# A change to a kernel

A Trainium2 kernel in Tile. Each change is traced through the code before it is run; then its result is given, and at the end why.

## The inputs

From the reference program:

~~~python
D_MODEL = 1024
BATCH = 1
SEQ = 512
DEPTH = 1
DEC_BATCH = 8
DEC_SEQ = 4
PAST_LEN = 4096
PAGE_SIZE = 128
SSD_INNER = D_MODEL
SSD_HEAD_DIM = 64
SSD_HEADS = SSD_INNER // SSD_HEAD_DIM
SSD_GROUPS = 2
SSD_STATE = 64
SSD_CONV = 4
SSD_CONV_CH = SSD_INNER + 2 * SSD_GROUPS * SSD_STATE
MLSTM_INNER = D_MODEL
MLSTM_HEADS = 4
MLSTM_HEAD_DIM = MLSTM_INNER // MLSTM_HEADS
CHUNK = 128
D_FF = ((8 * D_MODEL // 3 + 255) // 256) * 256
FFN_CONV = 3
IN_SPLITS = (SSD_INNER, SSD_CONV_CH, SSD_HEADS, MLSTM_INNER, MLSTM_INNER, MLSTM_INNER,
             2 * MLSTM_HEADS, MLSTM_INNER, 2 * D_MODEL)
N_IN = SSD_INNER + SSD_CONV_CH + SSD_HEADS + 4 * MLSTM_INNER + 2 * MLSTM_HEADS + 2 * D_MODEL
ALPHA = (2 * DEPTH) ** 0.25
BETA = (8 * DEPTH) ** -0.25
EPS = 1e-5
kernel_name = "hybrid_ssd_mlstm_convffn_step"
_first_inputs = setup_inputs
_narrow_inputs = setup_inputs
~~~

The reference program's inputs, by name, type and shape:

~~~text
x_prompt: float32 [1, 512, 1024]
x_sample: float32 [8, 4, 1024]
state_ssd: float32 [1, 8, 16, 64, 64]
state_ssd_conv: float32 [1, 8, 3, 1280]
state_mlstm_c: float32 [1, 8, 4, 256, 256]
state_mlstm_n: float32 [1, 8, 4, 256]
state_mlstm_m: float32 [1, 8, 4]
state_ffn_conv: float32 [1, 8, 2, 5632]
w_in: float32 [1, 1024, 8472]
ssd_conv_w: float32 [1, 4, 1280]
ssd_conv_b: float32 [1, 1280]
ssd_dt_bias: float32 [1, 16]
ssd_a_log: float32 [1, 16]
ssd_d: float32 [1, 16]
ssd_norm_w: float32 [1, 1024]
mlstm_gate_b: float32 [1, 8]
mlstm_norm_w: float32 [1, 1024]
w_branch_a: float32 [1, 1024, 1024]
w_branch_b: float32 [1, 1024, 1024]
w_out: float32 [1, 1024, 1024]
ln1_g: float32 [1, 1024]
ln1_b: float32 [1, 1024]
ffn_w_up: float32 [1, 1024, 5632]
ffn_conv_w: float32 [1, 3, 5632]
ffn_conv_b: float32 [1, 5632]
ffn_w_down: float32 [1, 2816, 1024]
ln2_g: float32 [1, 1024]
ln2_b: float32 [1, 1024]
~~~

## The kernel

This version passes the check below. Parts that the changes do not touch are left out, as marked.

~~~python
from contextlib import ExitStack, contextmanager
import concourse.bass as bass
import concourse.tile as tile
from concourse import mybir
from concourse._compat import with_exitstack
F32 = mybir.dt.float32
F32R = mybir.dt.float32r
BF16 = mybir.dt.bfloat16
AF = mybir.ActivationFunctionType
ALU = mybir.AluOpType
PSUM = bass.MemoryType.PSUM
T = 544
TP = 512
HF = ((0, 272), (272, 544))
NB = 8
DFF = 2816
NF = DFF // 128
ALPHA = 2.0 ** 0.25
EPS = 1e-5
BIG = 2.0 ** 100
_P = {}
_n = 0
for _name, _w in (
    ("rb", 1), ("cw", 40), ("cb", 10), ("dd", 8), ("nw", 8), ("mw", 8),
    ("g1", 8), ("b1", 8), ("g2", 8), ("b2", 8), ("fw", 132), ("fb", 44),
    ("arow", 1), ("m0", 8),
):
    _P[_name] = (_n, _n + _w)
    _n += _w
NPRM = _n
_C = {}
_n = 0
for _name, _w in (
    ("ident", 128), ("tri", 128), ("tri32", 32), ("mean", 128), ("ones", 128), ("bm", 8),
    ("bmq", 256), ("sgn", 1), ("sela", 16), ("selm", 4), ("selg", 128), ("m8", 8), ("g2", 2),
    ("rg", 64),
):
    _C[_name] = (_n, _n + _w)
    _n += _w
NCON = _n
@with_exitstack
def hybrid_step(ctx: ExitStack, tc: tile.TileContext, h):
    nc = tc.nc
    V, S, G, PE = nc.vector, nc.scalar, nc.gpsimd, nc.tensor
    con = ctx.enter_context(tc.tile_pool(name="con", bufs=1))
    wp = ctx.enter_context(tc.tile_pool(name="wp", bufs=2))
    kt = ctx.enter_context(tc.tile_pool(name="kt", bufs=1))
    pmm = ctx.enter_context(tc.tile_pool(name="pmm", bufs=4, space=PSUM))
    pms = ctx.enter_context(tc.tile_pool(name="pms", bufs=4, space=PSUM))
    def xt(name, dt=F32R):
        return kt.tile([128, T], dt, tag="x", name=name, bufs=16)
    def yt(shape, name, dt=F32):
        return kt.tile(shape, dt, tag="y", name=name, bufs=32)
    def qt(shape, name, dt=F32):
        return kt.tile(shape, dt, tag="q", name=name, bufs=12)
    def mm_ps(name="mm"):
        return pmm.tile([128, 512], F32, tag="mm", name=name)
    def ps(name="ps"):
        return pms.tile([128, 512], F32, tag="ps", name=name)
    def split(hi, lo, src, scale=None):
        if scale is None:
            S.copy(hi, src)
            V.tensor_sub(lo, src, hi.bitcast(F32))
        else:
            S.activation(hi, src, AF.Copy, scale=scale)
            V.scalar_tensor_tensor(lo, src, scale, hi.bitcast(F32), ALU.mult, ALU.subtract)
    def w_tiles():
        raw = wp.tile([128, 1024], F32, tag="raw", name="wraw", bufs=3)
        wh = wp.tile([128, 1024], F32R, tag="wh", name="wh", bufs=2)
        wl = wp.tile([128, 1024], F32R, tag="wl", name="wl", bufs=2)
        return raw, wh, wl
    side = []
    def aside(pieces, rate=1):
        side.append((pieces, rate))
    def load_w(src, n=1024, share=False):
        with tc.high_priority(offset=1000000):
            out = load_w_(src, n, share)
        for _ in range(side[0][1] if side else 0):
            if next(side[0][0], None) is None:
                side.pop(0)
                break
        return out
    def flush():
        while side:
            for _ in side.pop(0)[0]:
                pass
    @contextmanager
    def behind_weights():
        with tc.issue_after(last_split[0].ins), tc.issue_after(last_split[1].ins):
            yield
    last_split = [None, None]
    def load_w_(src, n, share):
        raw, wh, wl = w_tiles()
        nc.sync.dma_start(out=raw[:, :n], in_=src)
        last_split[0] = S.copy(wh[:, :n], raw[:, :n])
        m = 768 if share else n
        last_split[1] = V.tensor_sub(wl[:, :m], raw[:, :m], wh[:, :m].bitcast(F32))
        if m < n:
            G.tensor_sub(wl[:, m:n], raw[:, m:n], wh[:, m:n].bitcast(F32))
        return wh, wl
    def gemm_k(psl, w0, w1, x, first, last, halves=(0, 1)):
        xh, xl = x
        for p, hf in zip(psl, halves):
            a, b = HF[hf]
            PE.matmul(p[:, :272], w0, xh[:, a:b], start=first, stop=False)
            PE.matmul(p[:, :272], w0, xl[:, a:b], start=False, stop=False)
        for p, hf in zip(psl, halves):
            a, b = HF[hf]
            PE.matmul(p[:, :272], w1, xh[:, a:b], start=False, stop=last)
    def gemm(srcs, X, halves=(0, 1), share=False, bank=None):
        if not isinstance(srcs, list):
            srcs = [(srcs, 8)]
        psl = [(bank or mm_ps)() for _ in halves]
        kk = 0
        for src, nk in srcs:
            wh, wl = load_w(src, nk * 128, share)
            for k in range(nk):
                c = slice(k * 128, k * 128 + 128)
                gemm_k(psl, wh[:, c], wl[:, c], X[kk], kk == 0, kk == len(X) - 1, halves)
                kk += 1
        return psl
    epsc = con.tile([128, 4], F32, name="epsc")
# ... lines 123 to 131 left out
    X = []
    psf = [[mm_ps(), mm_ps()] for _ in range(2)] + [[ps(), ps()] for _ in range(2)]
    prm = con.tile([128, NPRM], F32, name="prm")
    cst = con.tile([128, NCON], F32, name="cst")
# ... lines 136 to 161 left out
    def P(name, i=None, n=1):
        a, b = _P[name]
        return prm[:, a:b] if i is None else prm[:, a + i : a + i + n]
    def C(name):
        a, b = _C[name]
        return cst[:, a:b]
    ident = C("ident")
    sela = con.tile([64, 16], F32R, name="sela")
    V.tensor_copy(sela, C("sela")[0:64])
    selw = con.tile([64, 4], F32R, name="selw")
    V.tensor_copy(selw, C("selm")[0:64])
    selm = con.tile([64, 4], F32R, name="selm")
    V.tensor_scalar(selm, C("selm")[0:64], -1.0, None, ALU.mult)
    identb = con.tile([128, 128], BF16, name="identb")
    V.tensor_copy(identb, ident)
    mneg32 = con.tile([128, 16, 32], BF16, name="mneg32")
    V.memset(mneg32, 0.0)
    V.tensor_scalar(
        mneg32[0:32], C("tri32")[0:32].unsqueeze(1).to_broadcast([32, 16, 32]), BIG, -BIG,
        ALU.mult, ALU.add,
    )
    w1 = h["w1"]
    OFF = dict(z=0, xs=8, q=15, k=23, v=31, o=39, ga=47, gb=55)
    mixp = ExitStack()
    big = mixp.enter_context(tc.tile_pool(name="big", bufs=1))
    work = mixp.enter_context(tc.tile_pool(name="work", bufs=1))
    def w2(shape, name, dt=F32):
        return work.tile(shape, dt, tag="w2", name=name, bufs=5)
    def w4(shape, name, dt=F32):
        return work.tile(shape, dt, tag="w4", name=name, bufs=3)
    def vmt(shape, name, dt=F32):
        return work.tile(shape, dt, tag="vm", name=name, bufs=1)
    def tiny(shape, name, dt=F32):
        return work.tile(shape, dt, tag="tiny", name=name, bufs=6)
    tm = big.tile([128, 5, 128], F32, name="tm")
    mHL = big.tile([64, T], F32R, name="mHL")
    wHL = big.tile([64, T], F32R, name="wHL")
    wcb = big.tile([128, 4, 12], F32, name="wcb")
    wse = big.tile([32, 4], F32, name="wse")
    dend = big.tile([32, 16], F32, name="dend")
    mo = big.tile([36, 9], F32, name="mo")
    smp = big.tile([128, 24, 32], F32, name="smp")
    def hl(dst, src, a):
        n = a.stop - a.start
        G.memset(dst.bitcast(F32), 0.0)
        S.copy(dst[0:n], src[a])
        (V if a.start else G).tensor_sub(dst[32 : 32 + n], src[a], dst[0:n].bitcast(F32))
    R = slice(32, 36)
    def row(n, name):
        return qt([n, T], name)
    rmask = row(36, "rmask")
# ... lines 213 to 222 left out
    S.activation(ea, ea, AF.Exp, scale=-1.0)
# ... lines 224 to 231 left out
    rt = row(128, "rt")
    G.memset(rt, 0.0)
    V.tensor_copy(rt[0:16], sp[0:16])
    arow = tiny([16, 1], "arow")
    S.activation(arow, P("arow")[0:16], AF.Exp)
    dtar = ea
    V.tensor_scalar(dtar[0:16], sp[0:16], arow, -1.0, ALU.mult, ALU.mult)
    acs = row(16, "acs")
    V.tensor_tensor_scan(acs, rmask[0:16], dtar[0:16], 0.0, ALU.mult, ALU.add)
    ecs = row(16, "ecs")
    S.activation(ecs, acs, AF.Exp)
    V.tensor_scalar(rt[64:80], acs, -1.0, None, ALU.mult)
    aHL = qt([64, T], "aHL", F32R)
    hl(aHL, acs, slice(0, 16))
    eHL = qt([64, T], "eHL", F32R)
    hl(eHL, ecs, slice(0, 16))
    lf, bcu, gr = ea, w_, u
    V.tensor_scalar(lf[R], sp[R], -1.0, None, ALU.mult)
    V.tensor_tensor_scan(bcu[R], rmask[R], lf[R], 0.0, ALU.mult, ALU.add)
    V.tensor_copy(gr[R], u[64:68])
    V.tensor_sub(gr[R], gr[R], bcu[R])
    V.tensor_copy(rt[R], gr[R])
    V.tensor_copy(z0[R, 128:512:128], bcu[R, 127:511:128])
    V.memset(z0[R, 512:544:4], -BIG)
# ... lines 256 to 302 left out
    bt = yt([128, T], "bt")
    ct = yt([128, T], "ct")
    xs = [yt([128, T], "xs") for _ in range(8)]
# ... lines 306 to 340 left out
    pw = ps("pw")
# ... lines 342 to 344 left out
    for c in range(4):
        PE.transpose(pt[:, c * 128 : c * 128 + 128], rt[:, c * 128 : c * 128 + 128], ident)
    V.tensor_copy(tm[:, 0:4], pt.rearrange("p (c r) -> p c r", c=4))
    pt = ps("ptm")
    PE.transpose(pt[0:32, 0:128], rt[:, 512:544], ident)
    PE.transpose(pt[0:32, 128:256], ws, ident)
    V.tensor_copy(tm[0:32, 4], pt[0:32, 0:128])
    V.tensor_copy(wse, pt[0:32, 128 + 32 : 128 + 36])
    V.tensor_copy(dend, pt[0:32, 128 : 128 + 16])
    nc.gpsimd.dma_start(out=h["o_sconv"], in_=cvo)
    gps = (slice(0, 64), slice(64, 128))
    SM = slice(512, 544)
    selp = [yt([64, 4, 128], "selp", F32R) for _ in range(2)]
    for q in range(2):
        sr = yt([64, 4, 128], "selr")
        nc.scalar.dma_start(out=sr, in_=h["selp"][:, 4 * q : 4 * q + 4])
        V.tensor_copy(selp[q], sr)
    btok = yt([128, 4, 128], "btok")
    pb = ps("pb")
    for c in range(4):
        PE.transpose(pb[:, c * 128 : c * 128 + 128], bt[:, c * 128 : c * 128 + 128], ident)
    S.copy(btok, pb.rearrange("p (c n) -> p c n", c=4))
    cbm = []
    for g in range(2):
        pb = ps("pb")
        for c in range(4):
            tk = slice(c * 128, c * 128 + 128)
            PE.matmul(pb[:, tk], bt[gps[g], tk], ct[gps[g], tk], start=True, stop=True)
        cb_ = yt([128, 4, 128], "cbm")
        V.tensor_mul(
            cb_, pb.rearrange("p (c n) -> p c n", c=4), C("tri").unsqueeze(1).to_broadcast([128, 4, 128])
        )
        cbm.append(cb_)
    def ssd_pair(j):
        px = ps("px")
        for c in range(4):
            PE.transpose(px[:, c * 128 : c * 128 + 128], xs[j][:, c * 128 : c * 128 + 128], ident)
        xdt = w2([128, 4, 2, 64], "xdt")
        V.tensor_mul(
            xdt, px.rearrange("p (c i e) -> p c i e", c=4, i=2),
            tm[:, 0:4, j:16:8].unsqueeze(3).to_broadcast([128, 4, 2, 64]),
        )
        ld = []
        xdw = w2([128, 4, 2, 64], "xdw")
        for i in range(2):
            hd = 8 * i + j
            pl = ps("pl")
            p3 = pl.rearrange("p (c t) -> p c t", c=4)
            PE.matmul(
                pl, sela[0:48, hd : hd + 1].to_broadcast([48, 128]), aHL[0:48, 0:512],
                start=True, stop=True,
            )
            l_ = yt([128, 4, 128], "ld")
            for c in range(4):
                V.tensor_scalar(l_[:, c], p3[:, c], tm[:, c, 64 + hd : 65 + hd], 0.0, ALU.add, ALU.min)
            S.activation(l_, l_, AF.Exp)
            G.tensor_mul(xdw[:, :, i], xdt[:, :, i], l_[:, :, 127:128].to_broadcast([128, 4, 64]))
            V.tensor_mul(l_, l_, cbm[i])
            ld.append(l_)
        pe_ = ps("pe")
        PE.matmul(pe_, selp[j // 4][0:48, j % 4], eHL[0:48, 0:512], start=True, stop=True)
        ch = yt([128, 512], "ch")
        V.tensor_mul(ch[:, 128:512], pe_[:, 128:512], ct[:, 128:512])
        cd = tiny([128, 4], "cd")
        V.tensor_copy(cd, pe_[:, 127:512:128])
        pst = ps("pst")
        for c in range(4):
            for i in range(2):
                PE.matmul(
                    pst[gps[i], c * 64 : c * 64 + 64], btok[:, c, gps[i]], xdw[:, c, i],
                    start=True, stop=True,
                )
        hv = w2([128, 4, 64], "hv")
        V.tensor_copy(hv[:, 0], pst[:, 0:64])
        for c in range(1, 4):
            V.scalar_tensor_tensor(
                hv[:, c], hv[:, c - 1], cd[:, c : c + 1], pst[:, c * 64 : c * 64 + 64], ALU.mult, ALU.add
            )
        nc.gpsimd.dma_start(out=h["o_hp"][:, j], in_=hv[:, 3])
        py = ps("py")
        for c in range(4):
            tk = slice(c * 128, c * 128 + 128)
            for i in range(2):
                PE.matmul(py[gps[i], tk], xdt[:, c, i], ld[i][:, c], start=True, stop=c == 0)
            if c:
                for i in range(2):
                    PE.matmul(py[gps[i], tk], hv[gps[i], c - 1], ch[gps[i], tk], start=False, stop=True)
        V.scalar_tensor_tensor(xs[j][:, 0:512], xs[j][:, 0:512], P("dd", j), py, ALU.mult, ALU.add)
    for j in range(8):
        ssd_pair(j)
    def ssd_samples():
        h0 = []
        for b in range(8):
            t_ = yt([128, 8, 64], "h0")
            nc.sync.dma_start(out=t_, in_=h["h0"][b])
            h0.append(t_)
        btk = tiny([32, 128], "btk")
        pb0, pb1 = ps("pb0"), ps("pb1")
        PE.transpose(pb0[0:32, 0:128], bt[:, SM], ident)
# ... lines 444 to 446 left out
        cb_ = tiny([32, 2, 32], "cbs")
        for g in range(2):
            V.tensor_mul(cb_[:, g], (pb0, pb1)[g][0:32, 128:160], C("tri32")[0:32])
        xdt = w4([32, 8, 2, 64], "xdts")
        for q in range(2):
            px = ps("px")
            for j in range(4):
                PE.transpose(px[0:32, j * 128 : j * 128 + 128], xs[4 * q + j][:, SM], ident)
            for i in range(2):
                V.tensor_mul(
                    xdt[:, 4 * q : 4 * q + 4, i],
                    px[0:32].rearrange("p (j i e) -> p j i e", j=4, i=2)[:, :, i],
                    tm[0:32, 4, 8 * i + 4 * q : 8 * i + 4 * q + 4].unsqueeze(2).to_broadcast([32, 4, 64]),
                )
        acm = yt([64, 16, 32], "acm", F32R)
        V.tensor_mul(
            acm, aHL[:, SM].bitcast(F32).unsqueeze(1).to_broadcast([64, 16, 32]),
            sela.bitcast(F32).unsqueeze(2).to_broadcast([64, 16, 32]),
        )
        sd = yt([64, 16, 32], "sd", F32R)
        V.tensor_scalar(
            sd, sela.bitcast(F32).unsqueeze(2).to_broadcast([64, 16, 32]), -1.0, None, ALU.mult
        )
        on = yt([64, 128], "on", F32R)
        V.tensor_copy(on, C("ones")[0:64])
        am = yt([64, 128], "am", F32R)
        G.memset(am.bitcast(F32), 0.0)
        V.tensor_copy(am[:, 0:32], aHL[:, SM].bitcast(F32))
        pl = ps("pl")
        p3 = pl.rearrange("p (h t) -> p h t", h=16)
        PE.matmul(p3, on[0:48], acm[0:48], start=True, stop=False)
        PE.matmul(p3, am[0:48], sd[0:48], start=False, stop=False)
        PE.matmul(p3, identb, mneg32, start=False, stop=True)
        ld = yt([32, 16, 32], "lds")
        S.activation(ld, p3[0:32], AF.Exp)
        for g in range(2):
            V.tensor_mul(
                ld[:, 8 * g : 8 * g + 8], ld[:, 8 * g : 8 * g + 8],
                cb_[:, g].unsqueeze(1).to_broadcast([32, 8, 32]),
            )
        xw = w4([128, 2, 8, 64], "xw", F32R)
# ... lines 488 to 536 left out
        pe_ = ps("pe")
# ... lines 538 to 541 left out
        cd = tiny([128, 72], "cds")
        V.tensor_copy(cd, pe_[:, 0:72])
        cde = cd[:, 8:72].rearrange("p (k b) -> p k b", k=8)
        po = ps("po")
        for b in range(8):
# ... lines 547 to 551 left out
            pst = ps("pst")
# ... lines 553 to 559 left out
            nc.gpsimd.dma_start(out=h["o_hs"][b], in_=h0[b])
        yo = yt([128, 8, 64], "yo")
        V.tensor_mul(
            yo, po.rearrange("p (k e) -> p k e", k=8), cd[:, 0:8].unsqueeze(2).to_broadcast([128, 8, 64])
        )
        py = ps("py")
        rg = C("rg").rearrange("p (g t) -> p g t", g=2)
        for j in range(8):
            for i in range(2):
                o = py[gps[i], j * 32 : j * 32 + 32]
                PE.matmul(o, xdt[:, j, i], ld[:, 8 * i + j], start=True, stop=False)
                PE.matmul(o, yo[:, j], rg[:, i], start=False, stop=True)
        for j in range(8):
            V.scalar_tensor_tensor(
                xs[j][:, SM], xs[j][:, SM], P("dd", j), py[:, j * 32 : j * 32 + 32], ALU.mult, ALU.add
            )
    ssd_samples()
    def qkv_head(hd):
        out = []
        for s in range(3):
            for d in range(2):
                j = 2 * hd + d
                psl = gemm(w1[OFF["qkv"[s]] + j], X)
                t_ = qt([128, T], "qkv"[s])
                for p, (a, b) in zip(psl, HF):
                    S.copy(t_[:, a:b], p[:, :272])
                G.tensor_copy(smp[:, 8 * s + j], t_[:, SM])
                out.append(t_)
        return out[0:2], out[2:4], out[4:6]
    heads = [qkv_head(hd) for hd in range(2)]
    sq = yt([128, T], "sqsum")
    Y = []
# ... lines 592 to 605 left out
        split(yh, yl, xs[j], scale=P("nw", j))
        Y.append((yh, yl))
    rsa = big.tile([128, T], F32, name="rsa")
# ... lines 609 to 612 left out
    S.activation(rsa, rsa, AF.Exp, scale=-0.5)
    hmt = []
    def o_gate(js):
        for j in js:
            psl = gemm(w1[OFF["o"] + j], X)
            t_ = yt([128, T], "hmt")
            for p, (a, b) in zip(psl, HF):
                S.activation(t_[:, a:b], p[:, :272], AF.Tanh, scale=0.5)
            V.tensor_scalar(t_, t_, 1.0, P("mw", j), ALU.add, ALU.mult)
            hmt.append(t_)
    def normalise(num, n, tmc, ss, m):
# ... lines 624 to 631 left out
        V.tensor_mul(xx[:n], xx[:n], ss[:n])
        V.tensor_scalar(xx[:n], xx[:n], 1.0 / 256.0, EPS, ALU.mult, ALU.add)
        G.tensor_tensor(xx[:n], xx[:n], epsc[:n, 1:2].to_broadcast([n, m]), ALU.pow)
        V.tensor_mul(rr[:n], rr[:n], xx[:n])
        return rr
    def mlstm_head(hd, q, k, v):
        pwm = ps("pwm")
        p3 = pwm.rearrange("p (c t) -> p c t", c=4)
        PE.matmul(
            pwm, selm[0:36, hd : hd + 1].to_broadcast([36, 128]), mHL[0:36, 0:512], start=True, stop=True
        )
        wt = w2([128, 4, 128], "wt")
        for c in range(4):
            V.tensor_scalar(wt[:, c], p3[:, c], tm[:, c, 32 + hd : 33 + hd], 0.0, ALU.add, ALU.min)
        S.activation(wt, wt, AF.Exp)
        G.tensor_mul(wt, wt, C("tri").unsqueeze(1).to_broadcast([128, 4, 128]))
        pss = ps("pss")
        for c in range(4):
            tk = slice(c * 128, c * 128 + 128)
            for d in range(2):
                PE.matmul(pss[:, tk], k[d][:, tk], q[d][:, tk], start=d == 0, stop=d == 1)
# ... lines 653 to 669 left out
        for z in range(2):
# ... lines 671 to 680 left out
            for c in range(2):
                split(
                    th[:, c], tl[:, c], pk[:, c * 256 : c * 256 + 256], wk[:, 2 * z + c : 2 * z + c + 1]
                )
                kh.append(th[:, c])
                kl.append(tl[:, c])
            if z == 0:
                yield 1
        pw = ps("pw")
        PE.matmul(
            pw, selw[0:36, hd : hd + 1].to_broadcast([36, 128]), wHL[0:36, 0:512], start=True, stop=True
        )
        qp = [None]
        for c in range(1, 4):
            tk = slice(c * 128, c * 128 + 128)
            t_ = yt([128, 2, 2, 128], "qp", F32R)
            for d in range(2):
                V.tensor_mul(q[d][:, tk], q[d][:, tk], pw[:, tk])
                split(t_[:, d, 0], t_[:, d, 1], q[d][:, tk])
            qp.append(t_)
        yield 1
        num = w4([128, 4, 257], "num")
        ss = tiny([128, 4], "ss")
        cm = cp = None
        def product(p, terms):
            for i, ((ah, al), (bh, bl)) in enumerate(terms):
                last = i == len(terms) - 1
                PE.matmul(p, ah, bh, start=i == 0, stop=False)
                PE.matmul(p, ah, bl, start=False, stop=False)
                PE.matmul(p, al, bh, start=False, stop=last)
# ... lines 711 to 748 left out
    def mlstm_samples():
        tmc = tm[0:32, 4]
        pwm = ps("pwm")
        p3 = pwm[:, 0:128].rearrange("p (h t) -> p h t", h=4)
        PE.matmul(p3, identb, mneg32[:, 0:4], start=True, stop=False)
        for hd in range(4):
            PE.matmul(
                p3[:, hd], selm[0:36, hd : hd + 1].to_broadcast([36, 128]), mHL[0:36, SM],
                start=False, stop=hd == 3,
            )
        wt = tiny([32, 4, 32], "wts")
        for hd in range(4):
            S.activation(wt[:, hd], p3[0:32, hd], AF.Exp, bias=tmc[:, 32 + hd : 33 + hd])
        pss = ps("pss")
        for hd in range(4):
# ... lines 764 to 793 left out
        vst = w4([128, 4, 258], "vst", F32R)
        S.copy(vst[0:32], v1)
        S.copy(vst[32:64], v1)
        V.tensor_sub(vst[64:96], v1, vst[0:32].bitcast(F32))
        V.tensor_sub(vst[96:128], v1, vst[0:32].bitcast(F32))
        yield 1
        pw = ps("pw")
        for hd in range(4):
            PE.matmul(
                pw[:, hd * 32 : hd * 32 + 32], selw[0:36, hd : hd + 1].to_broadcast([36, 128]),
                wHL[0:36, SM], start=True, stop=True,
            )
        qs = w2([128, 4, 2, 32], "qs")
        V.tensor_mul(
            qs, smp[:, 0:8].rearrange("p (h d) t -> p h d t", h=4),
            pw[:, 0:128].rearrange("p (h t) -> p h t", h=4).unsqueeze(2).to_broadcast([128, 4, 2, 32]),
        )
        qp = [w2([128, 4, 2, 32], "qp", F32R) for _ in range(2)]
        split(qp[0], qp[1], qs)
        nums = [w2([32, 2, 257], "nums") for _ in range(2)]
        ss = tiny([128, 4], "ss")
        bmq = C("bmq").rearrange("p (b t) -> p b t", b=8)
        for hd in range(4):
# ... lines 817 to 865 left out
        for hd in range(4):
# ... lines 867 to 874 left out
    def branch_a(j):
        pg = gemm(w1[OFF["ga"] + j], X)
        t_ = yt([128, T], "av")
        for p, (a, b) in zip(pg, HF):
            S.activation(t_[:, a:b], p[:, :272], AF.Tanh, scale=0.5)
        V.scalar_tensor_tensor(t_, t_, 1.0, rsa, ALU.add, ALU.mult)
        pa = gemm(h["wa"][j], Y)
        for p, (a, b) in zip(pa, HF):
            V.tensor_mul(t_[:, a:b], t_[:, a:b], p[:, :272])
        av.append(t_)
# ... lines 885 to 887 left out
    for hd in (1, 2):
# ... lines 889 to 897 left out
    def gate_b(j):
        pg = gemm(w1[OFF["gb"] + j], X)
        t_ = qt([128, T], "gb")
        for p, (a, b) in zip(pg, HF):
            ins = S.activation(t_[:, a:b], p[:, :272], AF.Tanh, scale=0.5)
        gb.append(t_)
        return ins
# ... lines 905 to 908 left out
    H = []
# ... lines 910 to 913 left out
    M = []
# ... lines 915 to 922 left out
        pb = gemm(h["wb"][j], H)
# ... lines 924 to 931 left out
    fp = ffn.enter_context(tc.tile_pool(name="fp", bufs=1))
    def ft(shape, name):
        return fp.tile(shape, F32, tag="fw", name=name, bufs=12)
    def lt(name, bufs):
        return fp.tile([128, 272], F32, tag=name, name=name, bufs=bufs)
    table = "natural_log_exp_and_others"
    class Norm:
        def __init__(self, r, hf, emit, sums, n):
            self.n = n
            self.r, self.hf, self.emit = r, hf, emit
            self.split = emit is emit1
            self.sum, self.sq = (t[:, slice(*HF[hf])] for t in sums)
        def before(self, k):
            if k >= self.n:
                V.scalar_tensor_tensor(self.r[k], self.r[k], ALPHA, self.neg, ALU.mult, ALU.add)
        def tile(self, k, p):
            if k < self.n:
                V.scalar_tensor_tensor(self.r[k], self.r[k], ALPHA, p, ALU.mult, ALU.add)
                if k == 0:
                    G.tensor_copy(self.sum, self.r[0])
                else:
                    G.tensor_add(self.sum, self.sum, self.r[k])
                if k == self.n - 1:
                    self.centre()
            else:
                V.tensor_add(self.r[k], self.r[k], p)
                self.late(k)
        def centre(self):
            c = ps("pcen")[:, :272]
            PE.matmul(c, C("ones"), self.sum, start=True, stop=True)
            self.neg = self.sum
            V.tensor_scalar(self.neg, c, -1.0 / (128 * self.n), None, ALU.mult)
            for k in range(self.n):
                V.tensor_add(self.r[k], self.r[k], self.neg)
                s = self.sq if k == 0 else lt("lsq", 2)
                S.activation(s, self.r[k], AF.Square)
                if k:
                    G.tensor_add(self.sq, self.sq, s)
        def late(self, k):
            s = lt("lsq", 2)
            S.activation(s, self.r[k], AF.Square)
            if k == self.n:
                self.dl, self.va = ps("pdel")[:, :272], ps("pvar")[:, :272]
            PE.matmul(self.dl, C("mean"), self.r[k], start=k == self.n, stop=k == 7)
            if k < 7:
                G.tensor_add(self.sq, self.sq, s)
            else:
                PE.matmul(self.va, C("mean"), self.sq, start=True, stop=False)
                PE.matmul(self.va, C("mean"), s, start=False, stop=True)
# ... lines 981 to 999 left out
        def finish_aside(self, n):
            def pieces():
                it = self.finish(n)
                while True:
                    with behind_weights():
                        if next(it, None) is None:
                            return
                    yield 1
            aside(pieces())
        def finish_now(self):
            for _ in self.finish(8):
                pass
    JW, JD = 1, 7
    X1 = [(xt("x1h"), xt("x1l")) for _ in range(8)]
    def emit1(k, hf, x, rs):
        b = P("b1", k)
        V.scalar_tensor_tensor(x, x, P("g1", k), rs, ALU.mult, ALU.mult)
        hi, lo = (t[:, slice(*HF[hf])] for t in X1[k])
        S.activation(hi, x, AF.Identity, bias=b)
        V.scalar_tensor_tensor(lo, x, b, hi.bitcast(F32), ALU.add, ALU.subtract)
    def in_order(product, ln, n):
        for j in range(n):
            product(ln, j)
        for j in range(n, 8):
            product(ln[:1], j)
        ln[0].finish_aside(2 if n < 3 else 4)
        for j in range(n, 8):
            product(ln[1:], j)
        flush()
    def wo(lns, j):
        for ln in lns:
            ln.before(j)
        psl = gemm(h["wo"][j], M, [ln.hf for ln in lns], len(lns) == 1)
        for ln, p in zip(lns, psl):
            ln.tile(j, p[:, :272])
    with tc.issue_after(last_tanh.ins):
        S.preload_act_table_set(table)
    sums = [yt([128, T], "lsum") for _ in range(2)]
    ln = [Norm([t[:, slice(*HF[hf])] for t in xres], hf, emit1, sums, 6) for hf in range(2)]
    in_order(wo, ln, JW)
    fh = fp.tile([128, 44, 8, 2], F32, name="fh")
    nc.gpsimd.dma_start(out=fh, in_=h["fconv"])
    fo = fp.tile([128, 44, 18], F32, name="fo")
    def up_raw(j):
        raw = ft([128, 562], "fraw")
        G.memset(raw[:, 0:2], 0.0)
        G.tensor_copy(raw[:, 514:562].rearrange("p (b i) -> p b i", b=8)[:, :, 0:2], fh[:, j])
        return raw
    def up_a(raw, p):
        S.copy(raw[:, 2:274], p[:, :272])
# ... lines 1050 to 1064 left out
    HS = []
    def up_out(gate, val):
        ins = S.activation(gate[:, 0:560], gate[:, 0:560], AF.Silu)
        hp = ft([128, T], "hp")
        V.tensor_mul(hp[:, 0:512], gate[:, 0:512], val[:, 0:512])
        sv = [x[:, 514:562].rearrange("p (b i) -> p b i", b=8)[:, :, 0:4] for x in (gate, val)]
        V.tensor_mul(hp[:, 512:544].rearrange("p (b i) -> p b i", b=8), sv[0], sv[1])
        new = qt if len(HS) < 6 else yt
        hi, lo = new([128, T], "fh_", F32R), new([128, T], "fl_", F32R)
        split(hi, lo, hp)
        HS.append((hi, lo))
        return ins
    NA = 3
# ... lines 1078 to 1097 left out
    def emit2(k, hf, x, rs):
        g, b = P("g2", k), P("b2", k)
        if k < 6:
            V.scalar_tensor_tensor(x, x, g, rs, ALU.mult, ALU.mult)
            S.activation(x, x, AF.Identity, bias=b)
        else:
            G.tensor_mul(x, x, rs)
            V.tensor_scalar(x, x, g, b, ALU.mult, ALU.add)
        if k % 2:
            nc.sync.dma_start(out=h["o_y"][hf, k // 2], in_=r2[hf][k // 2])
    def down(lns, j):
        srcs = [(h["wd"][j, :, 0:1024], 8), (h["wd"][j, :, 1024:2048], 8), (h["wd"][j, :, 2048:2816], 6)]
        for ln in lns:
            x = [t[:, slice(*HF[ln.hf])].bitcast(F32) for t in X1[j]]
            G.tensor_add(ln.r[j], x[0], x[1])
            ln.before(j)
        psl = gemm(srcs, HS, [ln.hf for ln in lns], len(lns) == 1)
        for ln, p in zip(lns, psl):
            ln.tile(j, p[:, :272])
    with tc.issue_after(last_silu.ins):
        S.preload_act_table_set(table)
    sums = [ft([128, T], "lsum") for _ in range(2)]
# ... lines 1120 to 1123 left out
def _constants():
    import numpy as np
    c = np.zeros((128, NCON), np.float32)
    def put(name, a):
        lo, hi = _C[name]
        a = np.asarray(a, np.float32)
        assert a.shape[1] == hi - lo, name
        c[: a.shape[0], lo:hi] = a
    i = np.arange(128)
    e = np.arange(16)
    s = np.arange(32)
    put("ident", np.eye(128))
    put("tri", i[:, None] <= i[None, :])
    put("tri32", (s[:, None] // 4 == s[None, :] // 4) & (s[:, None] <= s[None, :]))
    put("mean", np.full((128, 128), 1.0 / 1024.0))
    put("ones", np.ones((128, 128)))
    put("bm", (i[:, None] % 32) // 4 == np.arange(8)[None, :])
    put("bmq", np.broadcast_to((np.arange(8)[:, None] == s[None, :] // 4).reshape(1, 256), (128, 256)))
    put("sela", i[:64, None] % 32 == e[None, :])
    put("selm", i[:64, None] % 32 == np.arange(4)[None, :])
    put("selg", e[:, None] // 8 == i[None, :] // 64)
    put("m8", e[:, None] % 8 == np.arange(8)[None, :])
    put("g2", e[:, None] // 8 == np.arange(2)[None, :])
    put("rg", i[:, None] % 64 == np.arange(64)[None, :])
    sg = np.ones((68, 1))
    sg[32:36] = -1.0
    put("sgn", sg)
    return c
_OUTS = {
# ... lines 1153 to 1155 left out
def kernel(**inputs):
# ... lines 1157 to 1162 left out
    def blocks(w):
        K, N = w.shape
        return np.ascontiguousarray(
            w.reshape(K // 128, 128, N // 128, 128).transpose(2, 1, 0, 3).reshape(N // 128, 128, K)
        )
    def chan(v):
        return v.reshape(-1, 128).T
# ... lines 1170 to 1190 left out
    prm = np.zeros((128, NPRM), f32)
    def put(name, val):
        lo, hi = _P[name]
        prm[: val.shape[0], lo:hi] = val
# ... lines 1195 to 1207 left out
    put("b2", chan(a["ln2_b"][0]))
    put("fw", a["ffn_conv_w"][0].reshape(3, 44, 128).transpose(2, 1, 0).reshape(128, 132))
    put("fb", chan(a["ffn_conv_b"][0]))
    put("arow", a["ssd_a_log"][0][:, None])
    m0 = np.zeros((36, 8), f32)
    m0[32:36] = a["state_mlstm_m"][0].T
    put("m0", m0)
    d["prm"] = prm
    d["cst"] = _constants()
    rmask = np.ones((36, 544), f32)
    rmask[:, 0:512:128] = 0.0
    rmask[:, 512::4] = 0.0
    d["rmask"] = rmask
    d["sconv"] = np.ascontiguousarray(a["state_ssd_conv"][0][..., perm_c].reshape(8, 3, 10, 128).transpose(3, 2, 0, 1))
    d["fconv"] = np.ascontiguousarray(a["state_ffn_conv"][0].reshape(8, 2, 44, 128).transpose(3, 2, 0, 1))
    d["h0"] = np.ascontiguousarray(
        a["state_ssd"][0].reshape(8, 2, 8, 64, 64).transpose(0, 1, 4, 2, 3).reshape(8, 128, 8, 64)
    )
    cn = np.zeros((8, 4, 256, 258), f32)
    cn[..., :256] = a["state_mlstm_c"][0]
    cn[..., 256] = a["state_mlstm_n"][0]
    d["c0"] = np.ascontiguousarray(cn.reshape(8, 4, 2, 128, 258).transpose(1, 0, 3, 2, 4))
    e = np.arange(64)[:, None, None]
    m = np.arange(128)[None, None, :]
    d["selp"] = (e % 32 == 8 * (m // 64) + np.arange(8)[None, :, None]).astype(f32)
    nc = _bacc.Bacc("TRN2", target_bir_lowering=False, num_devices=1)
    arrays, hd = {}, {}
    for name, arr in d.items():
        arrays[f"in_{name}"] = arr
        hd[name] = nc.dram_tensor(f"in_{name}", arr.shape, F32, kind="ExternalInput").ap()
    for name, shape in _OUTS.items():
        hd[name] = nc.dram_tensor(f"out_{name}", shape, F32, kind="ExternalOutput").ap()
    with _tile.TileContext(nc, schedule_with_timeline_sim=True) as tc:
        hybrid_step(tc, hd)
    r = _run(nc, [arrays], core_ids=[0]).results[0]
# ... lines 1243 to 1261 left out
    return tuple(np.ascontiguousarray(t) for t in outs)
~~~

## The check

Each version is built for the chip and then run in the instruction-level simulator with its race detector on. The run must end, and the outputs must be finite and agree with the reference within bounds. A version can fail by a data race, a semaphore race, a deadlock, NaN or inf, wrong values, a read of memory that it has not written, or a refusal by the build. The simulator fills memory that was never written with NaN and refuses most reads of bytes that still belong to an earlier tile. Tile gives a tile its slot at its first write; tiles of one tag take their slots in the order in which the code first writes them, while other ready work may be reordered; a deadlock over slots is found when the kernel is built. The race detector takes semaphore waits and drains, with what follows from them, as order. Queue order serves between TensorE's matmuls and transposes, except in the row-tile case below; on another engine it does not order a compute instruction's write after an earlier compute instruction's read, whatever the distance. It also counts as data races, when nothing orders them, two engines on one PSUM bank and 32-partition quadrant, reads included; two matmuls from different row tiles of one tiling mode into one bank and quadrant; and two Pool instructions in which different Q7 cores both read or both write the same 16 partitions, the cores being counted from each operand's start partition. A wait on an engine's compute instruction covers its earlier compute instructions. Most reads of SBUF or PSUM bytes last written under another tensor's name are refused, padding included.

## Change 1, to the kernel above

~~~diff
--- before.py
+++ after.py
@@ -32,8 +32,8 @@
 _n = 0
 for _name, _w in (
     ("ident", 128), ("tri", 128), ("tri32", 32), ("mean", 128), ("ones", 128), ("bm", 8),
-    ("bmq", 256), ("sgn", 1), ("sela", 16), ("selm", 4), ("selg", 128), ("m8", 8), ("g2", 2),
-    ("rg", 64),
+    ("bmq", 256), ("sgn", 1), ("sela", 16), ("selb", 48), ("selm", 4), ("selg", 128), ("m8", 8),
+    ("g2", 2), ("rg", 64), ("triq", 64),
 ):
     _C[_name] = (_n, _n + _w)
     _n += _w
@@ -166,12 +166,12 @@
         a, b = _C[name]
         return cst[:, a:b]
     ident = C("ident")
-    sela = con.tile([64, 16], F32R, name="sela")
-    V.tensor_copy(sela, C("sela")[0:64])
-    selw = con.tile([64, 4], F32R, name="selw")
-    V.tensor_copy(selw, C("selm")[0:64])
-    selm = con.tile([64, 4], F32R, name="selm")
-    V.tensor_scalar(selm, C("selm")[0:64], -1.0, None, ALU.mult)
+    sela = con.tile([128, 16], F32R, name="sela")
+    V.tensor_copy(sela, C("sela"))
+    selw = con.tile([128, 4], F32R, name="selw")
+    V.tensor_copy(selw, C("selm"))
+    selm = con.tile([128, 4], F32R, name="selm")
+    V.tensor_scalar(selm, C("selm"), -1.0, None, ALU.mult)
     identb = con.tile([128, 128], BF16, name="identb")
     V.tensor_copy(identb, ident)
     mneg32 = con.tile([128, 16, 32], BF16, name="mneg32")
@@ -194,8 +194,8 @@
     def tiny(shape, name, dt=F32):
         return work.tile(shape, dt, tag="tiny", name=name, bufs=6)
     tm = big.tile([128, 5, 128], F32, name="tm")
-    mHL = big.tile([64, T], F32R, name="mHL")
-    wHL = big.tile([64, T], F32R, name="wHL")
+    mHL = big.tile([128, T], F32R, name="mHL")
+    wHL = big.tile([128, T], F32R, name="wHL")
     wcb = big.tile([128, 4, 12], F32, name="wcb")
     wse = big.tile([32, 4], F32, name="wse")
     dend = big.tile([32, 16], F32, name="dend")
@@ -241,9 +241,21 @@
     ecs = row(16, "ecs")
     S.activation(ecs, acs, AF.Exp)
     V.tensor_scalar(rt[64:80], acs, -1.0, None, ALU.mult)
-    aHL = qt([64, T], "aHL", F32R)
-    hl(aHL, acs, slice(0, 16))
-    eHL = qt([64, T], "eHL", F32R)
+    aHL = qt([128, 288], "aHL", F32R)
+    G.memset(aHL.bitcast(F32), 0.0)
+    ah = qt([16, T], "ah", F32R)
+    S.copy(ah, acs)
+    for r in range(2):
+        o = aHL[:, 0:256].rearrange("p (c t) -> p c t", c=4)
+        hi, fu = (
+            x[:, 0:512].rearrange("p (c r t) -> p c r t", c=4, r=2)[:, :, r] for x in (ah.bitcast(F32), acs)
+        )
+        G.tensor_copy(o[64 * r : 64 * r + 16], hi)
+        G.tensor_sub(o[64 * r + 32 : 64 * r + 48], fu, hi)
+    G.tensor_copy(aHL[0:16, 256:288], ah[:, 512:544].bitcast(F32))
+    G.tensor_sub(aHL[32:48, 256:288], acs[:, 512:544], ah[:, 512:544].bitcast(F32))
+    aS = aHL[:, 256:288]
+    eHL = qt([128, T], "eHL", F32R)
     hl(eHL, ecs, slice(0, 16))
     lf, bcu, gr = ea, w_, u
     V.tensor_scalar(lf[R], sp[R], -1.0, None, ALU.mult)
@@ -354,27 +366,24 @@
     nc.gpsimd.dma_start(out=h["o_sconv"], in_=cvo)
     gps = (slice(0, 64), slice(64, 128))
     SM = slice(512, 544)
-    selp = [yt([64, 4, 128], "selp", F32R) for _ in range(2)]
-    for q in range(2):
-        sr = yt([64, 4, 128], "selr")
-        nc.scalar.dma_start(out=sr, in_=h["selp"][:, 4 * q : 4 * q + 4])
-        V.tensor_copy(selp[q], sr)
     btok = yt([128, 4, 128], "btok")
     pb = ps("pb")
     for c in range(4):
         PE.transpose(pb[:, c * 128 : c * 128 + 128], bt[:, c * 128 : c * 128 + 128], ident)
     S.copy(btok, pb.rearrange("p (c n) -> p c n", c=4))
-    cbm = []
+    cbm = yt([128, 2, 4, 64], "cbm")
     for g in range(2):
         pb = ps("pb")
         for c in range(4):
-            tk = slice(c * 128, c * 128 + 128)
-            PE.matmul(pb[:, tk], bt[gps[g], tk], ct[gps[g], tk], start=True, stop=True)
-        cb_ = yt([128, 4, 128], "cbm")
+            for r in range(2):
+                tk = slice(c * 128 + r * 64, c * 128 + r * 64 + 64)
+                PE.matmul(
+                    pb[gps[r], c * 64 : c * 64 + 64], bt[gps[g], tk], ct[gps[g], tk], start=True, stop=True
+                )
         V.tensor_mul(
-            cb_, pb.rearrange("p (c n) -> p c n", c=4), C("tri").unsqueeze(1).to_broadcast([128, 4, 128])
-        )
-        cbm.append(cb_)
+            cbm[:, g], pb[:, 0:256].rearrange("p (c n) -> p c n", c=4),
+            C("triq").unsqueeze(1).to_broadcast([128, 4, 64]),
+        )
     def ssd_pair(j):
         px = ps("px")
         for c in range(4):
@@ -384,52 +393,71 @@
             xdt, px.rearrange("p (c i e) -> p c i e", c=4, i=2),
             tm[:, 0:4, j:16:8].unsqueeze(3).to_broadcast([128, 4, 2, 64]),
         )
-        ld = []
+        sel = yt([128, 3, 2, 64], "sel", F32R)
+        S.copy(
+            sel, C("selb")[:, 6 * j : 6 * j + 6].rearrange("p (z m) -> p z m", z=3).unsqueeze(3).to_broadcast(
+                [128, 3, 2, 64])
+        )
+        sel = sel.rearrange("p z m e -> p z (m e)")
+        pl = ps("pl")
+        p4 = pl.rearrange("p (i c t) -> p i c t", i=2, c=4)
+        for i in range(2):
+            PE.matmul(
+                pl[:, 256 * i : 256 * i + 256], sel[:, i], aHL[:, 0:256], start=True, stop=True
+            )
+        ld = yt([128, 2, 4, 64], "ld")
+        for i in range(2):
+            asum = tm[:, 0:4, 64 + 8 * i + j : 65 + 8 * i + j].to_broadcast([128, 4, 64])
+            V.tensor_tensor(ld[:, i], p4[:, i], asum, ALU.min)
+            V.tensor_sub(ld[:, i], ld[:, i], asum)
+        S.activation(ld, ld, AF.Exp)
         xdw = w2([128, 4, 2, 64], "xdw")
         for i in range(2):
-            hd = 8 * i + j
-            pl = ps("pl")
-            p3 = pl.rearrange("p (c t) -> p c t", c=4)
-            PE.matmul(
-                pl, sela[0:48, hd : hd + 1].to_broadcast([48, 128]), aHL[0:48, 0:512],
-                start=True, stop=True,
+            G.tensor_mul(xdw[:, :, i], xdt[:, :, i], ld[:, i, :, 63:64].to_broadcast([128, 4, 64]))
+        V.tensor_mul(ld, ld, cbm)
+        pe_ = ps("pe")
+        PE.matmul(pe_, sel[:, 2], eHL[:, 0:512], start=True, stop=True)
+        ch = yt([128, 512], "ch")
+        V.tensor_mul(ch[:, 64:512], pe_[:, 64:512], ct[:, 64:512])
+        cd = tiny([128, 8], "cd")
+        V.tensor_copy(cd, pe_[:, 63:512:64])
+        pst = [ps("pst") for _ in range(2)]
+        for c in range(4):
+            for r in range(2):
+                for i in range(2):
+                    PE.matmul(
+                        pst[r][gps[i], c * 64 : c * 64 + 64], btok[gps[r], c, gps[i]], xdw[gps[r], c, i],
+                        start=True, stop=True,
+                    )
+        hv = w2([128, 8, 64], "hv")
+        V.tensor_copy(hv[:, 0], pst[0][:, 0:64])
+        for k in range(1, 8):
+            o = (k // 2) * 64
+            V.scalar_tensor_tensor(
+                hv[:, k], hv[:, k - 1], cd[:, k : k + 1], pst[k % 2][:, o : o + 64], ALU.mult, ALU.add
             )
-            l_ = yt([128, 4, 128], "ld")
-            for c in range(4):
-                V.tensor_scalar(l_[:, c], p3[:, c], tm[:, c, 64 + hd : 65 + hd], 0.0, ALU.add, ALU.min)
-            S.activation(l_, l_, AF.Exp)
-            G.tensor_mul(xdw[:, :, i], xdt[:, :, i], l_[:, :, 127:128].to_broadcast([128, 4, 64]))
-            V.tensor_mul(l_, l_, cbm[i])
-            ld.append(l_)
-        pe_ = ps("pe")
-        PE.matmul(pe_, selp[j // 4][0:48, j % 4], eHL[0:48, 0:512], start=True, stop=True)
-        ch = yt([128, 512], "ch")
-        V.tensor_mul(ch[:, 128:512], pe_[:, 128:512], ct[:, 128:512])
-        cd = tiny([128, 4], "cd")
-        V.tensor_copy(cd, pe_[:, 127:512:128])
-        pst = ps("pst")
+        nc.gpsimd.dma_start(out=h["o_hp"][:, j], in_=hv[:, 7])
+        py = [ps("py") for _ in range(2)]
         for c in range(4):
+            for r in range(2):
+                for i in range(2):
+                    PE.matmul(
+                        py[r][gps[i], c * 64 : c * 64 + 64], xdt[gps[r], c, i], ld[gps[r], i, c],
+                        start=c == 0, stop=False,
+                    )
+        for k in range(1, 8):
+            o = (k // 2) * 64
             for i in range(2):
                 PE.matmul(
-                    pst[gps[i], c * 64 : c * 64 + 64], btok[:, c, gps[i]], xdw[:, c, i],
-                    start=True, stop=True,
+                    py[k % 2][gps[i], o : o + 64], hv[gps[i], k - 1], ch[gps[i], k * 64 : k * 64 + 64],
+                    start=False, stop=k > 5,
                 )
-        hv = w2([128, 4, 64], "hv")
-        V.tensor_copy(hv[:, 0], pst[:, 0:64])
-        for c in range(1, 4):
+        x4 = xs[j][:, 0:512].rearrange("p (c r t) -> p c r t", c=4, r=2)
+        for r in range(2):
             V.scalar_tensor_tensor(
-                hv[:, c], hv[:, c - 1], cd[:, c : c + 1], pst[:, c * 64 : c * 64 + 64], ALU.mult, ALU.add
+                x4[:, :, r], x4[:, :, r], P("dd", j), py[r][:, 0:256].rearrange("p (c t) -> p c t", c=4),
+                ALU.mult, ALU.add,
             )
-        nc.gpsimd.dma_start(out=h["o_hp"][:, j], in_=hv[:, 3])
-        py = ps("py")
-        for c in range(4):
-            tk = slice(c * 128, c * 128 + 128)
-            for i in range(2):
-                PE.matmul(py[gps[i], tk], xdt[:, c, i], ld[i][:, c], start=True, stop=c == 0)
-            if c:
-                for i in range(2):
-                    PE.matmul(py[gps[i], tk], hv[gps[i], c - 1], ch[gps[i], tk], start=False, stop=True)
-        V.scalar_tensor_tensor(xs[j][:, 0:512], xs[j][:, 0:512], P("dd", j), py, ALU.mult, ALU.add)
     for j in range(8):
         ssd_pair(j)
     def ssd_samples():
@@ -458,24 +486,24 @@
                     px[0:32].rearrange("p (j i e) -> p j i e", j=4, i=2)[:, :, i],
                     tm[0:32, 4, 8 * i + 4 * q : 8 * i + 4 * q + 4].unsqueeze(2).to_broadcast([32, 4, 64]),
                 )
-        acm = yt([64, 16, 32], "acm", F32R)
+        acm = yt([128, 16, 32], "acm", F32R)
         V.tensor_mul(
-            acm, aHL[:, SM].bitcast(F32).unsqueeze(1).to_broadcast([64, 16, 32]),
-            sela.bitcast(F32).unsqueeze(2).to_broadcast([64, 16, 32]),
-        )
-        sd = yt([64, 16, 32], "sd", F32R)
+            acm, aS.bitcast(F32).unsqueeze(1).to_broadcast([128, 16, 32]),
+            sela.bitcast(F32).unsqueeze(2).to_broadcast([128, 16, 32]),
+        )
+        sd = yt([128, 16, 32], "sd", F32R)
         V.tensor_scalar(
-            sd, sela.bitcast(F32).unsqueeze(2).to_broadcast([64, 16, 32]), -1.0, None, ALU.mult
-        )
-        on = yt([64, 128], "on", F32R)
-        V.tensor_copy(on, C("ones")[0:64])
-        am = yt([64, 128], "am", F32R)
+            sd, sela.bitcast(F32).unsqueeze(2).to_broadcast([128, 16, 32]), -1.0, None, ALU.mult
+        )
+        on = yt([128, 128], "on", F32R)
+        V.tensor_copy(on, C("ones"))
+        am = yt([128, 128], "am", F32R)
         G.memset(am.bitcast(F32), 0.0)
-        V.tensor_copy(am[:, 0:32], aHL[:, SM].bitcast(F32))
+        V.tensor_copy(am[:, 0:32], aS.bitcast(F32))
         pl = ps("pl")
         p3 = pl.rearrange("p (h t) -> p h t", h=16)
-        PE.matmul(p3, on[0:48], acm[0:48], start=True, stop=False)
-        PE.matmul(p3, am[0:48], sd[0:48], start=False, stop=False)
+        PE.matmul(p3, on, acm, start=True, stop=False)
+        PE.matmul(p3, am, sd, start=False, stop=False)
         PE.matmul(p3, identb, mneg32, start=False, stop=True)
         ld = yt([32, 16, 32], "lds")
         S.activation(ld, p3[0:32], AF.Exp)
@@ -567,8 +595,11 @@
         for j in range(8):
             for i in range(2):
                 o = py[gps[i], j * 32 : j * 32 + 32]
-                PE.matmul(o, xdt[:, j, i], ld[:, 8 * i + j], start=True, stop=False)
-                PE.matmul(o, yo[:, j], rg[:, i], start=False, stop=True)
+                PE.matmul(o, xdt[:, j, i], ld[:, 8 * i + j], start=j == 0, stop=False)
+        for j in range(8):
+            for i in range(2):
+                o = py[gps[i], j * 32 : j * 32 + 32]
+                PE.matmul(o, yo[:, j], rg[:, i], start=False, stop=j == 7)
         for j in range(8):
             V.scalar_tensor_tensor(
                 xs[j][:, SM], xs[j][:, SM], P("dd", j), py[:, j * 32 : j * 32 + 32], ALU.mult, ALU.add
@@ -638,7 +669,7 @@
         pwm = ps("pwm")
         p3 = pwm.rearrange("p (c t) -> p c t", c=4)
         PE.matmul(
-            pwm, selm[0:36, hd : hd + 1].to_broadcast([36, 128]), mHL[0:36, 0:512], start=True, stop=True
+            pwm, selm[:, hd : hd + 1].to_broadcast([128, 128]), mHL[:, 0:512], start=True, stop=True
         )
         wt = w2([128, 4, 128], "wt")
         for c in range(4):
@@ -688,7 +719,7 @@
                 yield 1
         pw = ps("pw")
         PE.matmul(
-            pw, selw[0:36, hd : hd + 1].to_broadcast([36, 128]), wHL[0:36, 0:512], start=True, stop=True
+            pw, selw[:, hd : hd + 1].to_broadcast([128, 128]), wHL[:, 0:512], start=True, stop=True
         )
         qp = [None]
         for c in range(1, 4):
@@ -753,7 +784,7 @@
         PE.matmul(p3, identb, mneg32[:, 0:4], start=True, stop=False)
         for hd in range(4):
             PE.matmul(
-                p3[:, hd], selm[0:36, hd : hd + 1].to_broadcast([36, 128]), mHL[0:36, SM],
+                p3[:, hd], selm[:, hd : hd + 1].to_broadcast([128, 128]), mHL[:, SM],
                 start=False, stop=hd == 3,
             )
         wt = tiny([32, 4, 32], "wts")
@@ -800,8 +831,8 @@
         pw = ps("pw")
         for hd in range(4):
             PE.matmul(
-                pw[:, hd * 32 : hd * 32 + 32], selw[0:36, hd : hd + 1].to_broadcast([36, 128]),
-                wHL[0:36, SM], start=True, stop=True,
+                pw[:, hd * 32 : hd * 32 + 32], selw[:, hd : hd + 1].to_broadcast([128, 128]),
+                wHL[:, SM], start=True, stop=True,
             )
         qs = w2([128, 4, 2, 32], "qs")
         V.tensor_mul(
@@ -1140,6 +1171,12 @@
     put("bm", (i[:, None] % 32) // 4 == np.arange(8)[None, :])
     put("bmq", np.broadcast_to((np.arange(8)[:, None] == s[None, :] // 4).reshape(1, 256), (128, 256)))
     put("sela", i[:64, None] % 32 == e[None, :])
+    r3, j3, m3 = i[:, None, None], np.arange(8)[None, :, None], np.arange(2)[None, None, :]
+    put("selb", np.stack([
+        (r3 % 32 == j3) & (r3 // 64 == m3), (r3 % 32 == 8 + j3) & (r3 // 64 == m3),
+        (r3 < 64) & (r3 % 32 == 8 * m3 + j3),
+    ], 2).reshape(128, 48))
+    put("triq", i[:, None] % 64 <= np.arange(64)[None, :])
     put("selm", i[:64, None] % 32 == np.arange(4)[None, :])
     put("selg", e[:, None] // 8 == i[None, :] // 64)
     put("m8", e[:, None] % 8 == np.arange(8)[None, :])
@@ -1215,7 +1252,8 @@
     d["prm"] = prm
     d["cst"] = _constants()
     rmask = np.ones((36, 544), f32)
-    rmask[:, 0:512:128] = 0.0
+    rmask[0:16, 0:512:64] = 0.0
+    rmask[16:36, 0:512:128] = 0.0
     rmask[:, 512::4] = 0.0
     d["rmask"] = rmask
     d["sconv"] = np.ascontiguousarray(a["state_ssd_conv"][0][..., perm_c].reshape(8, 3, 10, 128).transpose(3, 2, 0, 1))
@@ -1227,9 +1265,6 @@
     cn[..., :256] = a["state_mlstm_c"][0]
     cn[..., 256] = a["state_mlstm_n"][0]
     d["c0"] = np.ascontiguousarray(cn.reshape(8, 4, 2, 128, 258).transpose(1, 0, 3, 2, 4))
-    e = np.arange(64)[:, None, None]
-    m = np.arange(128)[None, None, :]
-    d["selp"] = (e % 32 == 8 * (m // 64) + np.arange(8)[None, :, None]).astype(f32)
     nc = _bacc.Bacc("TRN2", target_bir_lowering=False, num_devices=1)
     arrays, hd = {}, {}
     for name, arr in d.items():
~~~

### Trace

1. The diff in order.
- Constants: `selb` (48 columns) and `triq` (64) are added to `cst`.
- `sela`, `selw`, `selm`, `mHL`, `wHL` grow from 64 to 128 partitions.
- `aHL` becomes [128, 288], built by Pool copies and subtractions from a new `ah`; `eHL` becomes 128 partitions.
- `selp` goes; `cbm` becomes one [128, 2, 4, 64] tile.
- `ssd_pair` is rewritten for chunks of 64 tokens: `sel`, `pl`, `ld`, `pst[0..1]`, `hv` with 8 states, `py[0..1]`.
- `ssd_samples`: full-partition operands, and the `py` loop is split with `start=j == 0`.
- `mlstm_head` and `mlstm_samples`: operands [0:36] become full.
- Host: `selb`, `triq`, the `rmask` period for rows 0:16, `selp` removed.

2. Host constants. Each stacked array is [128, 8, 2]; stacking on axis 2 gives [128, 8, 3, 2], so 6 columns per j, 48 in all. `selb[:, 6*j : 6*j+6]` seen as (z=3, m=2) matches. `triq` is 128 by 64. `sela` and `selm` fill rows 0..63 and `c` starts as zeros, so rows 64..127 hold finite zeros. Closed.

3. Are the widened `mHL`, `wHL` and `eHL` written over 128 partitions? `hl` starts with `G.memset(dst.bitcast(F32), 0.0)` over all of `dst`; the calls for `mHL` and `wHL` lie in omitted lines, but nothing shows them bypassing `hl`. For `eHL`, `S.copy(dst[0:n], ...)` overlaps the memset and must wait for it; the Pool `tensor_sub` then waits for the `S.copy`. That chain orders memset before subtraction. Closed for `eHL`.

4. `aHL` lacks that chain. `G.memset(aHL...)` covers 128 partitions from start 0, so core 2 writes 32..47, core 4 writes 64..79 and core 6 writes 96..111. Next, `S.copy(ah, acs)` writes another tile and does not depend on the memset. For r=0 the `tensor_sub` writes `o[32:48]`; counted from its operand start, that is core 0. For r=1 the copy writes 64..79 and the subtraction 96..111, both on core 0. Different Q7 cores therefore write the same 16 partitions as the memset. The Trainium skill's GPSIMD page says that consecutive Pool instructions are no barrier between cores. Is there a transitive wait? The inputs `ah` and `acs` come from Scalar and Vector instructions that have no reason to wait for this memset. A wait the builder adds for Pool's own write-after-write would close it, and no printed line shows one. Left as a possible race.

5. `cbm`: for g, both r use `bt[gps[g]]` and `ct[gps[g]]`, so all eight matmuls of one `pb` come from row tile 64*g. Outputs go to `pb[gps[r]]`, columns up to 256. One row tile per bank. Closed.

6. `ld` arithmetic. `dtar = sp * arow * -1` is negative, so `acs` is at most 0. `sel[:, i]` picks hi and lo rows with weight +1, hence `pl = acs(t)`. `rt[64:80]` is `acs` times -1, unchanged context, and the former code added that column and took the minimum with 0, so `tm[:, c, 64+hd]` is `-acs(s)`. The new code calls it `asum` and computes `min(acs(t), -acs(s)) - (-acs(s))`. Example: acs(t) = -3, acs(s) = -1 gives min(-3, 1) - 1 = -4, where the former gave -2. On the diagonal the former gave 0; the new gives 2*acs(t). The mask only zeroes s > t, so the kept decays are wrong. The subtraction would suit +acs(s), and no changed line makes the column so. Wrong finite values in `xdw`, `ld`, `o_hp` and what is computed from them.

7. `pst`: `pst[r][gps[i]]` is written from `btok[gps[r]]` and `xdw[gps[r]]`. Bank r sees only row tile 64*r. The Vector chain reads `pst[k % 2]` at (k//2)*64: k=1 bank 1 at 0; k=4 bank 0 at 128; k=7 bank 1 at 192. Indices agree with `cd[:, k]`, taken at column 63+64*k. Closed.

8. `py`, first phase: c=0..3, r, i write `py[r][gps[i]]` from `xdt[gps[r]]`, so bank 0 comes from row tile 0 and bank 1 from row tile 64. `start=c == 0` clears both quadrant pairs of each bank once, and later columns find clear bits and overwrite. Flags close.

9. `py`, second phase: k=1..7, i write `py[k % 2][gps[i]]` from `hv[gps[i], k-1]`, row tile 64*i. Trip k=1, i=0: row tile 0 into `py[1][0:64]`, columns 0..63. The first phase wrote `py[1][0:64]` from row tile 64, last at c=3, r=1, i=0. Trip k=2, i=1: row tile 64 into `py[0][64:128]`, which row tile 0 wrote at c=3, r=0, i=1. At k=7, i=0 the mix on bank 1 is again row tile 0 after row tile 64. Both phases have K=64 and M=64, hence one tiling mode.

10. Does something order the two? The k=1 matmul waits for `hv[:, 0]`, a Vector copy out of `pst[0]`, and for `ch`, from `pe_`. Both depend on matmuls before the `py` group; neither depends on the c=3 `py` matmul. The four `ps` slots are held by `pst[0]`, `pst[1]`, `py[0]` and `py[1]`, so the next pair's `px` cannot bring in a helpful wait before `pst[0]` is released. Queue order does not serve across row tiles: the PSUM page of the Trainium skill says that different row tiles may not access one bank at once and that software must synchronise them. The former code had K=128 then K=64, with row tile i only in quadrants `gps[i]`, so two row tiles of one mode never shared a quadrant. This race stands, in every pair.

11. Remaining places. Samples: `start=j == 0` clears each quadrant pair before its first use; j>0 overwrites clear bits, then `yo` accumulates. The row-0 K=32 and the K=128 forms are different modes. `aS` is columns 256:288, written in rows 0:16 and 32:48 and zero elsewhere. Full-K `on`, `acm`, `am` and `sd` are all written. The output stores of `hv[:, 7]` and the strided `x4` views match their shapes. These close.

12. Weighing: step 9 is a bank-and-quadrant conflict between row tiles that no wait orders. It is met in the first `ssd_pair`, while the simulation runs. Step 4 may show another race even earlier. The wrong decay of step 6 is certain too, but appears only when outputs are compared. The forecast is a data race first.

Verdict before the run: it fails with a data race (chance of passing: 3 in 100).

### Result

The version failed with a data race.

~~~text
PsumBankConflict: PSUM bank conflict (core 0): PE WRITE(py_1163) and the earlier PE WRITE(py_1163) both use PSUM bank 4, partitions 0-31, and nothing orders them: the earlier instruction is PE instruction #793 and engine PE is only synchronized with PE instructions through #775. PSUM collision: two Tensor Engine matmuls from different row tiles (stationary operands at SBUF partitions 64 and 0, tiling mode 64x64) write the same PSUM bank quadrant (partitions 0-63 and 0-63) without ordering. The PE array runs different row tiles of one tiling mode concurrently; on trn2 this is NRT error 1004 (PSUM_COLLISION) at 4 or more fp32 columns per matmul and silently wrong sums at 1-2 columns.
Prior Instruction I-1178 :  PE Matmult out=[dt.float32@py_1163_set+192:[[512, 64], [1, 64]]] in=[dt.float32@ld_1118_set+32960:[[512, 64], [1, 64]], dt.float32@xdt_1111_set+33152:[[512, 64], [1, 64]]] start_tensor_calc=False stop_tensor_calc=False tile_size=(64, 64) tile_position=(64, 0) 
Current Instruction I-1180 :  PE Matmult wait:S[DVE_49]>=128 out=[dt.float32@py_1163_set:[[512, 64], [1, 64]]] in=[dt.float32@ch_1130_set+64:[[512, 64], [1, 64]], dt.float32@hv_1152_set:[[512, 64], [1, 64]]] start_tensor_calc=False stop_tensor_calc=False tile_size=(64, 64) tile_position=(0, 0) 
~~~

## Trying a fix

Steps 9 and 10 found this: I-1178 (row tile 64, `py_1163` columns 192 onward) precedes I-1180 (row tile 0), with PE synchronized only through #775. Each row tile needs its own bank, its partial products added on Vector. Step 6's sign slip is mended too.

~~~diff
--- before.py
+++ after.py
@@ -409,6 +409,6 @@
         for i in range(2):
             asum = tm[:, 0:4, 64 + 8 * i + j : 65 + 8 * i + j].to_broadcast([128, 4, 64])
-            V.tensor_tensor(ld[:, i], p4[:, i], asum, ALU.min)
-            V.tensor_sub(ld[:, i], ld[:, i], asum)
+            V.tensor_tensor(ld[:, i], p4[:, i], asum, ALU.add)
+            V.tensor_scalar(ld[:, i], ld[:, i], 0.0, None, ALU.min)
         S.activation(ld, ld, AF.Exp)
         xdw = w2([128, 4, 2, 64], "xdw")
@@ -443,20 +443,22 @@
                 for i in range(2):
                     PE.matmul(
-                        py[r][gps[i], c * 64 : c * 64 + 64], xdt[gps[r], c, i], ld[gps[r], i, c],
-                        start=c == 0, stop=False,
+                        py[r][gps[i], (2 * c + r) * 64 : (2 * c + r) * 64 + 64],
+                        xdt[gps[r], c, i], ld[gps[r], i, c],
+                        start=c == 0, stop=c == 3 and i != r,
                     )
         for k in range(1, 8):
-            o = (k // 2) * 64
             for i in range(2):
                 PE.matmul(
-                    py[k % 2][gps[i], o : o + 64], hv[gps[i], k - 1], ch[gps[i], k * 64 : k * 64 + 64],
-                    start=False, stop=k > 5,
+                    py[i][gps[i], k * 64 : k * 64 + 64], hv[gps[i], k - 1], ch[gps[i], k * 64 : k * 64 + 64],
+                    start=False, stop=k == 7,
                 )
         x4 = xs[j][:, 0:512].rearrange("p (c r t) -> p c r t", c=4, r=2)
+        y4 = [t.rearrange("p (c r t) -> p c r t", c=4, r=2) for t in py]
         for r in range(2):
             V.scalar_tensor_tensor(
-                x4[:, :, r], x4[:, :, r], P("dd", j), py[r][:, 0:256].rearrange("p (c t) -> p c t", c=4),
-                ALU.mult, ALU.add,
+                x4[:, :, r], x4[:, :, r], P("dd", j), y4[r][:, :, r], ALU.mult, ALU.add,
             )
+        V.tensor_add(x4[gps[0], :, 1], x4[gps[0], :, 1], y4[0][gps[0], :, 1])
+        V.tensor_add(x4[gps[1], 1:4, 0], x4[gps[1], 1:4, 0], y4[1][gps[1], 1:4, 0])
     for j in range(8):
         ssd_pair(j)
~~~

Bank `py[0]` now receives only row tile 0 and `py[1]` only row tile 64, still in two slots. Token columns keep both phases apart or accumulating, and the two added sums skip the one unwritten block. Decay again is acs(t) - acs(s), capped at 0. Remaining risks are unprinted sample lines, the Pool hazard of step 4, which this run did not report, and a fault later in the run. Chance of passing: 77 in 100.

The patched version passed the check.

The run confirms that the row-tile conflict is gone; it was not run on a chip. The sign hunk was not tested alone. The patch cures the fault and keeps chunks of 64, at the price of two more Vector additions in each pair. "Each row tile needs its own bank" is too strong: a wait between the loops would also do. "the one unwritten block" is false: nine blocks of 64 columns stay unwritten, and the sums read none.

## Why change 1 failed

The deciding rule is in the Trainium skill's PSUM page and the message: different row tiles of one tiling mode may not write one bank and quadrant unsynchronised, disjoint columns included. Before the change the first products into `py` had K=128, and in the K=64 ones into `py` row tile i wrote only `gps[i]`.

A chip can be harmed: where the two matmuls overlap, with 64 fp32 columns each, the page and message give PSUM_COLLISION, error 1004.

The trace in hindsight. The forecast was right. Steps 9 and 10 decided it, and they hold: one finds the conflict, the other shows that no wait covers it.

Step 6 is a real second fault by the code's arithmetic: with acs(t) = -3 and acs(s) = -1 the exponent is -4, not -2. The patched version leaves `asum` at -acs(s), adds it to `pl` and then takes the minimum with 0. The failing version's values were never compared.

Step 4's possible Pool race was not reported, and those `aHL` lines stand unchanged in the patched version, which settles the doubt for the checker only; the protecting wait is not printed. Step 3 rested on left-out `hl` calls for `mHL` and `wHL`.

To carry over. Where matmuls contract over so few partitions that they run in row tiles, list for every PSUM bank and quadrant which row tiles write it across all loops. Between different row tiles of one tiling mode require a wait or an explicit drain, even for disjoint columns, or keep them in different banks or quadrants.
